# A change to a kernel

A Trainium2 kernel in raw Bass. Each change is traced through the code before it is run; then its result is given, and at the end why.

## The inputs

From the reference program:

~~~python
D_MODEL = 1024
BATCH = 1
SEQ = 512
DEPTH = 2
GRID_W = 64
CTX_LEN = 256
EPS = 1e-6
ROPE_BASE = 10000.0
HEAD_DIM = 64
SWA_HEADS = 6
SWA_KV_HEADS = 2
SWA_WINDOW = 128
SWA_BLOCK = 128
GDN_HEADS = 6
GDN_DK = 64
GDN_DV = 64
GDN_CONV = 5
GDN_CHUNK = 64
MLA_HEADS = 4
MLA_Q_RANK = 192
MLA_KV_RANK = 128
MLA_NOPE = 64
MLA_ROPE = 32
MLA_V = 64
MLA_BLOCK = 128
D_MIX = SWA_HEADS * HEAD_DIM + GDN_HEADS * GDN_DV + MLA_HEADS * MLA_V
GDN_QKV = 2 * GDN_HEADS * GDN_DK + GDN_HEADS * GDN_DV
PROJ_SPLITS = (SWA_HEADS * HEAD_DIM, SWA_KV_HEADS * HEAD_DIM, SWA_KV_HEADS * HEAD_DIM,
               GDN_QKV, GDN_HEADS * GDN_DV, 4 * GDN_HEADS,
               MLA_Q_RANK, MLA_KV_RANK, MLA_ROPE)
D_PROJ = sum(PROJ_SPLITS)
N_EXPERTS = 64
MOE_TOP_K = 8
MOE_GROUPS = 8
MOE_TOPK_GROUPS = 4
D_EXPERT = 256
D_SHARED = 256
ROUTED_SCALE = 2.5
MOE_BLOCK = 128
kernel_name = "hybrid_dit_hymba_swa_gdn_mla_moe"
~~~

The reference program's inputs, by name, type and shape:

~~~text
x: float32 [1, 512, 1024]
c: float32 [1, 1024]
ctx: float32 [1, 256, 1024]
c_ctx: float32 [1024]
ada_w: float32 [2, 1024, 6144]
ada_b: float32 [2, 6144]
mix_norm_pre: float32 [2, 1024]
mix_norm_post: float32 [2, 1024]
ffn_norm_pre: float32 [2, 1024]
ffn_norm_post: float32 [2, 1024]
w_in: float32 [2, 1024, 2552]
w_out: float32 [2, 1024, 1024]
swa_sink: float32 [2, 6]
gdn_conv_w: float32 [2, 5, 1152]
gdn_a_log: float32 [2, 2, 6]
gdn_dt_bias: float32 [2, 2, 6]
gdn_norm_w: float32 [2, 64]
mla_q_norm: float32 [2, 192]
mla_w_uq: float32 [2, 192, 384]
mla_kv_norm: float32 [2, 128]
mla_w_ukv: float32 [2, 128, 512]
router_w: float32 [2, 1024, 64]
router_bias: float32 [2, 64]
expert_w_gate: float32 [2, 64, 1024, 256]
expert_w_up: float32 [2, 64, 1024, 256]
expert_w_down: float32 [2, 64, 256, 1024]
shared_w_gate: float32 [2, 1024, 256]
shared_w_up: float32 [2, 1024, 256]
shared_w_down: float32 [2, 256, 1024]
~~~

## The kernel

This version passes the check below. Parts that the changes do not touch are left out, as marked.

~~~python
import numpy as np
import concourse.bass as bass
from concourse import mybir
from contextlib import ExitStack
F32 = mybir.dt.float32
I32 = mybir.dt.int32
ACT = mybir.ActivationFunctionType
ALU = mybir.AluOpType
AX = mybir.AxisListType
P = 128
D = 1024
DK = D // P
# ... lines 13 to 15 left out
NTOK = NT * P
EPS = 1e-6
GRID_W = 64
SWA_H, SWA_KV, HD = 6, 2, 64
GH = 6
MH, MNOPE, MROPE = 4, 64, 32
MQ = MNOPE + MROPE
QR, KVR = 192, 128
O_K = SWA_H * HD
# ... lines 25 to 37 left out
CHUNK = 64
NLEV = 6
NE, TOPK, DE = 64, 8, 256
NGRP, GSZ, TOPG = 8, 8, 4
# ... lines 42 to 45 left out
def shape_constants():
    parts, at = {}, {}
    i = np.arange(P)
    same = (i[:, None] // CHUNK) == (i[None, :] // CHUNK)
# ... lines 50 to 68 left out
    def rope(dim):
        half = dim // 2
# ... lines 71 to 89 left out
        at[k] = (n, n + v.shape[1])
# ... lines 91 to 97 left out
    at, n = {}, 0
    for k, w in COLS + ROWS:
        at[k] = (n, n + w)
# ... lines 101 to 151 left out
def build(nc, A, out):
    C_AT = shape_constants()[1]
    S_AT, NSMALL = small_layout()
    NCONST = max(b for _, b in C_AT.values())
    dram = lambda name, shape, dt=F32: nc.dram_tensor(name, shape, dt).ap()
# ... lines 157 to 159 left out
    cat_dram = dram("cat", (NTOK, D))
# ... lines 161 to 163 left out
    with outer:
        arena = Arena(outer.enter_context(nc.sbuf_tensor("arena", [P, ARENA_WORDS], F32)), ARENA_WORDS)
        sbuf = arena.take
        psum = outer.enter_context(nc.psum_tensor("psum", [P, 8, 512], F32))
# ... lines 168 to 172 left out
        def cst(name, a=0, b=None):
            lo, hi = C_AT[name]
            return const[:, lo + a:(lo + b if b is not None else hi)]
        def par(l, name, a=0, b=None):
            lo, hi = S_AT[name]
# ... lines 178 to 194 left out
        def phase_modulation():
            NB = 4
            st, S = ExitStack(), Sems(nc, "mod")
            with st:
# ... lines 199 to 205 left out
                with nc.Block() as block:
# ... lines 207 to 215 left out
                    def _(act):
                        act.wait_ge(cond_in, 16)
                        nc.scalar.activation(sc[:, :, :], cc[:, :, :], ACT.Silu).then_inc(silu_done, 1)
                        for b in range(NB):
                            act.wait_ge(prod, b + 1)
                            nc.scalar.copy(row[:, b], psum[:, b, :]).then_inc(row_ready, 1)
# ... lines 222 to 249 left out
        def make_rows(l, tag, kinds, rows):
            st, S = ExitStack(), Sems(nc, f"rows{tag}{l}")
            n_items = 2 * len(kinds)
            with st:
# ... lines 254 to 256 left out
                with nc.Block() as block:
                    @block.vector
                    def _(dve):
# ... lines 260 to 270 left out
                        for n in range(n_items):
                            if n >= 2:
                                dve.wait_ge(bcast, n - 1)
                            nc.vector.tensor_tensor(
                                diag[:, n % 2].rearrange("p (k c) -> p k c", c=P),
                                cst("ident").unsqueeze(1).to_broadcast([P, DK, P]),
                                col[:, n // 2, n % 2].unsqueeze(2).to_broadcast([P, DK, P]), ALU.mult).then_inc(diag_ready, 1)
# ... lines 278 to 306 left out
        def phase_front(l, nq, vb, featroom, lateroom):
# ... lines 308 to 322 left out
            with st:
# ... lines 324 to 351 left out
                prod, out_done, set_up, astep = S("prod"), S("out_done"), S("set_up"), S("astep")
# ... lines 353 to 362 left out
                with nc.Block() as block:
                    @block.sync
                    def _(sp):
# ... lines 366 to 380 left out
                        if l == 0:
                            for b in range(FULL, NBMAX, 8):
                                sp.dma_start(y_dram[b * P:(b + 8) * P, :].rearrange("(b p) d -> p b d", p=P),
                                             const[:, 0:D].unsqueeze(1).to_broadcast([P, 8, D])).then_inc(filled, 16)
# ... lines 385 to 409 left out
                    def _(act):
# ... lines 411 to 415 left out
                        def evict_chan(j, s):
# ... lines 417 to 420 left out
                            nc.scalar.copy(chan[:, j, a:a + w], bank(n, w)).then_inc(out_done, 1)
# ... lines 422 to 426 left out
                        def take_feat(j):
# ... lines 428 to 430 left out
                            nc.scalar.copy(feat[:, :, j * P:(j + 1) * P], flat.rearrange("p (i n) -> p i n", n=P)).then_inc(feat_ready, 1)
                        def evict_tok(i, c):
# ... lines 433 to 435 left out
                            if c == 0:
# ... lines 437 to 441 left out
                                nc.scalar.copy(p_[:, O_CKV:W_PATT], ps[:, W_VB + SWA_KV * HD:]).then_inc(out_done, 1)
                            elif c == 1:
# ... lines 444 to 446 left out
                                nc.scalar.activation(z_[:, 0:Z_A], ps[:, O_K:], ACT.Silu).then_inc(out_done, 1)
                            else:
                                nc.scalar.activation(z_[:, Z_A:], ps[:, 0:GH * HD - Z_A], ACT.Silu).then_inc(z_ready, 1)
                                nc.scalar.copy(p_[:, O_CQ:O_CKV], ps[:, GH * HD - Z_A:]).then_inc(out_done, 1)
# ... lines 451 to 454 left out
                        def take_unit(i):
# ... lines 456 to 459 left out
                            nc.scalar.copy(gkT[:, :, i * P:(i + 1) * P], flat[:, 384:768].rearrange("p (m n) -> p m n", n=P)).then_inc(u_out, 1)
                        def square_latent(i):
                            if i:
                                act.wait_ge(up_done, i)
                            act.wait_ge(out_done, number["tok", i, 2 if asked(i) else 0] + 1)
# ... lines 465 to 468 left out
                        def take_latent(i):
# ... lines 470 to 477 left out
                            nc.scalar.copy(skT[:, sl], psum[:, 0, 3 * P:4 * P]).then_inc(copied1, 1)
                        def take_heads(i):
# ... lines 480 to 483 left out
                            nc.scalar.copy(mkT[0:MQ, :, sl], psum[0:MQ, 1, :].rearrange("p (m n) -> p m n", n=P)).then_inc(copied2, 1)
# ... lines 485 to 529 left out
                    def _(dve):
# ... lines 531 to 559 left out
                        for j in range(NGT):
                            dve.wait_ge(out_done, 2 * j + 2)
# ... lines 562 to 577 left out
                        for i in range(NT):
# ... lines 579 to 581 left out
                            nc.vector.tensor_tensor(v, v, nrm[:, i].unsqueeze(2).to_broadcast([P, 12, HD]), ALU.mult).then_inc(unit_done, 1)
# ... lines 583 to 593 left out
                        for i in range(NT):
                            p_ = patt[:, i % 2]
                            lo = 0 if asked(i) else O_K
# ... lines 597 to 634 left out
                            nc.vector.tensor_copy(km[:, :, MNOPE:MQ], kr[:, :].unsqueeze(1).to_broadcast([P, MH, MROPE])).then_inc(qk_done, 1)
                            dve.wait_ge(qk_done, i + 1)
                    @block.tensor
                    def _(pe):
                        def item(it):
                            kind, a, b = it
                            n = number[it]
                            if n >= 4:
                                pe.wait_ge(out_done, n - 3)
# ... lines 644 to 688 left out
                        def up(i):
# ... lines 690 to 694 left out
                            if asked(i):
                                nc.tensor.matmul(psum[:, 2, 0:MH * MQ], cT[:, 0:P], wuq[:, 0, :], start=True, stop=False)
                                nc.tensor.matmul(psum[:, 2, 0:MH * MQ], cT[0:QR - P, P:2 * P], wuq[0:QR - P, 1, :], start=False, stop=True)
                            nc.tensor.matmul(psum[:, 3, :], cT[:, 2 * P:3 * P], wukv[:, :], start=True, stop=True).then_inc(up_done, 1)
                        def turn_heads(i):
                            pe.wait_ge(qk_done, i + 1)
                            for h in range(MH):
# ... lines 702 to 746 left out
        def phase_attention(l, nq, vb, sqT, skT, mqT, mkT, mv, cat):
            units = []
            for h in range(SWA_H + MH):
                for i in range(nq):
                    swa = h < SWA_H
# ... lines 752 to 758 left out
            NU = len(units)
            blocks = [(0, b) for b in range(4, 12)] + [(1, b) for b in range(4)] if l == 0 else [(1, b) for b in range(4, 12)]
            EVERY = NU // len(blocks)
            OUT, MOD = 6, 7
            st, S = ExitStack(), Sems(nc, f"at{l}")
            with st:
# ... lines 765 to 776 left out
                cat_out = S("cat_out")
                step, scored, nb_done, exp_done, turned, et_done, pv_done, out_done = (
                    S("step"), S("scored"), S("nb_done"), S("exp_done"), S("turned"), S("et_done"), S("pv_done"), S("out_done"))
                sflat = lambda u: psum[:, 2 * (u % 2):2 * (u % 2) + 2, :].rearrange("p b n -> p (b n)")
                span = lambda un: (512 - P * len(un[3]), 512 + CTXN)
                tflat = psum[:, 4:6, :].rearrange("p b n -> p (b n)")
                with nc.Block() as block:
                    @block.sync
                    def _(sp):
                        for n, (ml, b) in enumerate(blocks):
# ... lines 787 to 796 stand in the diff
                            h, i, swa, local, keys = units[u]
                            if u >= 2:
                                pe.wait_ge(exp_done, u - 1)
                            if swa:
                                g, j = h // 3, h % 3
                                q, k = sqT[:, j, i * P:(i + 1) * P], kz[:, g]
                            else:
                                q, k = mqT[0:MQ, h - SWA_H, i * P:(i + 1) * P], mkT[0:MQ, h - SWA_H, :]
# ... lines 805 to 814 left out
                        def values(u):
                            h, i, swa, local, keys = units[u]
                            pe.wait_ge(et_done, u + 1)
                            if u:
                                pe.wait_ge(out_done, u)
                            for c, kt in enumerate(keys):
                                v = vb[:, kt, (h // 3) * HD:(h // 3 + 1) * HD] if swa else mv[:, kt, h - SWA_H, :]
# ... lines 822 to 836 left out
                        for u in range(NU):
                            n, at = u // EVERY, u % EVERY
                            if u + 1 < NU:
# ... lines 840 to 847 left out
                        values(NU - 1)
                    @block.vector
                    def _(dve):
# ... lines 851 to 876 left out
                        def write(u):
                            h, i = units[u][0:2]
                            c = h * HD if h < SWA_H else (SWA_H + GH + h - SWA_H) * HD
                            dve.wait_ge(pv_done, u + 1)
                            nc.vector.tensor_scalar(cat[:, i, c:c + HD], psum[:, OUT, (u % 2) * HD:(u % 2 + 1) * HD], den[:, u % 4:u % 4 + 1], None,
                                                    ALU.mult).then_inc(out_done, 1)
                            dve.wait_ge(out_done, u + 1)
# ... lines 884 to 886 left out
                        for u in range(NU):
# ... lines 888 to 896 left out
                        if NU >= 2:
                            write(NU - 2)
                        norm(NU - 1)
                        write(NU - 1)
                    @block.scalar
                    def _(act):
# ... lines 903 to 914 left out
                        for g in range(SWA_KV):
                            nc.scalar.copy(kz[64 * g:64 * g + 64, g], skT[64 * g:64 * g + 64, :]).then_inc(kz_ready, 1)
                        for u in range(min(2, NU)):
                            exps(u)
                        for u in range(NU):
# ... lines 920 to 923 left out
                            nc.scalar.copy(ET[:, u % 2, 0:n], tflat[:, 0:n]).then_inc(et_done, 1)
                            m = u // EVERY
                            if m < len(blocks) and u % EVERY == 1:
# ... lines 927 to 929 left out
                                nc.scalar.copy(row[:, :], psum[:, MOD, :]).then_inc(row_ready, 1)
                            if u + 2 < NU:
                                exps(u + 2)
                S.end()
        def phase_gdn_prepare(l, vb, feat, gqT, gkT, U, WT, QT, IT, KO, gS):
            st, S = ExitStack(), Sems(nc, f"gp{l}")
            H2 = 2 * GH
            B0 = SWA_KV * HD
            GW = GH * CHUNK
            LAST = NLEV - 1
# ... lines 940 to 945 stand in the diff
                g = sbuf(st, "g", [P, NT, H2])
                na = sbuf(st, "na", [P, H2])
                gc = sbuf(st, "gc", [P, NT, H2])
                nb = sbuf(st, "nbg", [P, NT, H2])
                eg = sbuf(st, "eg", [P, NT, H2])
                ek = sbuf(st, "ek", [P, NT, H2])
                step, astep, g_ready, sums, gc_ready, eg_ready = (
                    S("step"), S("astep"), S("g_ready"), S("sums"), S("gc_ready"), S("eg_ready"))
# ... lines 954 to 959 stand in the diff
                    [S(f"{name}{c}") for c in range(4)] for name in ("x_prod", "x_done", "dt_prod", "dt_done", "tr_done", "d_done")]
                half = lambda r: slice(64 * r, 64 * r + 64)
                chain = lambda G, d: 2 * (G % 2) + d
                nth = lambda G, v: LAST * (G // 2) + v
                blk = lambda q, m: slice((3 * q + m) * CHUNK, (3 * q + m + 1) * CHUNK)
                v6 = lambda ap: ap.rearrange("p (b n) -> p b n", n=CHUNK)
                b6 = lambda ap: ap.unsqueeze(1).to_broadcast([P, GH, CHUNK])
# ... lines 967 to 972 stand in the diff
                        live = [(G, a + 1)] if G < NT else []
                        if G and a < 2:
                            live.append((G - 1, a + 4))
                        slots.append((G, a, live))
                with nc.Block() as block:
                    @block.scalar
                    def _(act):
# ... lines 980 to 992 left out
                        def gates(H):
                            for d in range(2):
                                act.wait_ge(rowed, 2 * H + d + 1)
                                nc.scalar.activation(KO[:, H, d], psum[:, d, 0:GW], ACT.Exp).then_inc(exp_done, 1)
                        def take_q(H):
                            for d in range(2):
                                act.wait_ge(q_turned, 2 * H + d + 1)
                                nc.scalar.copy(QT[:, H, d], psum[:, d, 0:GW]).then_inc(q_copied, 1)
                        def take_inverse(G, v):
                            for d in range(2):
                                c = chain(G, d)
                                act.wait_ge(tr_done[c], nth(G, v) + 1)
                                nc.scalar.copy(U[:, G, d], psum[:, 4 + c, 0:GW]).then_inc(d_done[c], 1)
                        def tail(G):
                            for d in range(2):
                                act.wait_ge(u_prod, 2 * G + d + 1)
                                nc.scalar.copy(U[:, G, d], psum[:, 4 + chain(G, d), 0:GW]).then_inc(u_copied, 1)
                            act.wait_ge(wt_prod, 2 * G + 2)
# ... lines 1011 to 1016 stand in the diff
                        for G, a, live in slots:
                            if a == 0 and G + 1 < NT:
# ... lines 1019 to 1024 stand in the diff
                                    take_inverse(T, v)
                            if a == 2 and G + 1 < NT:
                                take_inverse(G + 1, 0)
                    @block.gpsimd
                    def _(pool):
                        def scaled(out_, src, sc, i, d):
                            return nc.gpsimd.tensor_tensor(out_.rearrange("p (h e) -> p h e", e=HD), src.rearrange("p (h e) -> p h e", e=HD),
                                                           sc[:, i, d * GH:(d + 1) * GH].unsqueeze(2).to_broadcast([P, GH, HD]), ALU.mult)
                        def per_head(t, i, d):
                            return t[:, i, d * GH:(d + 1) * GH].rearrange("p (m q) -> p q m", q=2).unsqueeze(3).to_broadcast([P, 2, 3, CHUNK])
                        qmn = lambda ap: ap.rearrange("p (q m n) -> p q m n", q=2, m=3)
                        wide = lambda ap: ap.unsqueeze(1).unsqueeze(1).to_broadcast([P, 2, 3, CHUNK])
                        def exponents(H):
                            for d in range(2):
                                nc.gpsimd.tensor_tensor(qmn(KO[:, H, d]), wide(cst("reach", d * CHUNK, (d + 1) * CHUNK)),
                                                        per_head(g, H, d), ALU.mult).then_inc(trig_done, 1)
                                nc.gpsimd.tensor_tensor(qmn(U[:, H, d]), wide(cst("beyond", d * CHUNK, (d + 1) * CHUNK)),
# ... lines 1042 to 1044 left out
                                scaled(QT[:, H, d], feat[:, H, 0:GH * HD], eg, H, d).then_inc(qe_done, 1)
                        def first_level(H):
                            for d in range(2):
                                n = 2 * H + d
                                pool.wait_ge(lt_done, n + 1)
# ... lines 1050 to 1057 stand in the diff
                                n = 2 * H + d
                                if H >= 2:
                                    pool.wait_ge(wt_prod, n - 3)
                                scaled(kg[:, H % 2, d], feat[:, H, GH * HD:2 * GH * HD], eg, H, d).then_inc(kg_done, 1)
                                pool.wait_ge(it_done, n + 1)
# ... lines 1063 to 1075 left out
                    def _(pe):
# ... lines 1077 to 1082 left out
                        for r in range(2):
                            last = nc.tensor.matmul(psum[:, 2 + r, 0:NT * H2], cst("half", r * P, (r + 1) * P), gv, start=True, stop=True)
# ... lines 1085 to 1087 left out
                        def gate_rows(H):
                            for d in range(2):
# ... lines 1090 to 1092 left out
                                nc.tensor.matmul(psum[:, d, 0:GW], cst("chunk"), KO[:, H, d], start=True, stop=False)
                                nc.tensor.matmul(psum[:, d, 0:GW], cst("ident"), U[:, H, d], start=False, stop=True).then_inc(rowed, 1)
                        def products(H):
# ... lines 1096 to 1099 left out
                            for f, other in ((0, gkT), (1, gqT)):
                                for m in range(3):
                                    for q in range(2):
                                        for r in range(2):
                                            sl = slice(H * P + 64 * r, H * P + 64 * r + 64)
                                            last = nc.tensor.matmul(psum[half(r), 2 + q, (3 * f + m) * CHUNK:(3 * f + m + 1) * CHUNK],
                                                                    gkT[half(q), m, sl], other[half(q), m, sl], start=True, stop=True)
                            last.then_inc(kk_done, 1)
                        def turn_q(H):
                            for d in range(2):
                                n = 2 * H + d
                                pe.wait_ge(qe_done, n + 1)
                                pe.wait_ge(exp_done, n + 1)
                                for k in range(3):
                                    last = nc.tensor.transpose(psum[:, d, k * P:(k + 1) * P], QT[:, H, d, k * P:(k + 1) * P], cst("ident"))
# ... lines 1115 to 1127 stand in the diff
                                pe.wait_ge(x_done[c], nth(G, v - 1) + 1)
                                for m, q in heads:
                                    for r in range(2):
                                        b = blk(q, m)
                                        last = nc.tensor.matmul(psum[half(r), 4 + c, b], X[half(r), c, b], DT[half(r), G % 3, d, b], start=True, stop=True)
# ... lines 1133 to 1159 stand in the diff
                                for m, q in heads:
# ... lines 1161 to 1167 stand in the diff
                        turn_q(0)
                        turn_inverse(0, 0)
                        for G, a, live in slots:
# ... lines 1171 to 1176 stand in the diff
                                products(G + 1)
                            if a == 2 and G:
                                solve(G - 1)
                            for T, v in live:
                                correct(T, v)
                            if front:
                                turn_q(G + 1)
                            for T, v in live:
                                if v < LAST:
# ... lines 1186 to 1189 left out
                    def _(dve):
                        ch = Chain(dve, step)
                        ch(nc.vector.tensor_scalar(sp_[:, :, 0:H2], vb[:, :, B0:B0 + H2], -1.0, None, ALU.mult))
                        ch(nc.vector.tensor_tensor(sp_[:, :, H2:2 * H2], vb[:, :, B0 + H2:B0 + 2 * H2],
                                                   par(l, "dt_bias").unsqueeze(1).to_broadcast([P, NT, H2]), ALU.add))
                        dve.wait_ge(astep, 4)
                        ch(nc.vector.scalar_tensor_tensor(out=sp_[:, :, :], in0=sp_[:, :, :], scalar=0.0, in1=tmp[:, :, :], op0=ALU.max, op1=ALU.add))
                        nc.vector.scalar_tensor_tensor(out=g[:, :, :], in0=sp_[:, :, H2:2 * H2], scalar=-1.0,
                                                       in1=na[:, :].unsqueeze(1).to_broadcast([P, NT, H2]),
# ... lines 1199 to 1206 left out
                        def gated(H):
                            dve.wait_ge(kk_done, H + 1)
                            for d in range(2):
                                dve.wait_ge(exp_done, 2 * H + d + 1)
                                nc.vector.tensor_tensor(two(WT[:, H, d]), psum[:, 2:4, 0:192], two(KO[:, H, d]), ALU.mult).then_inc(lt_done, 1)
                                nc.vector.tensor_tensor(two(IT[:, H, d]), psum[:, 2:4, 192:384], two(KO[:, H, d]), ALU.mult).then_inc(it_done, 1)
                        def mask(G, v):
                            for d in range(2):
                                c = chain(G, d)
                                lo = (d * NLEV + v) * CHUNK
                                dve.wait_ge(x_prod[c], nth(G, v - 1) + 1)
                                nc.vector.tensor_tensor(v6(X[:, c]), v6(psum[:, 4 + c, 0:GW]), b6(cst("level", lo, lo + CHUNK)), ALU.mult).then_inc(x_done[c], 1)
                        def update(G, v):
                            for d in range(2):
                                c = chain(G, d)
                                dve.wait_ge(dt_prod[c], nth(G, v - 1) + 1)
                                nc.vector.tensor_tensor(DT[:, G % 3, d], DT[:, G % 3, d], psum[:, 4 + c, 0:GW], ALU.subtract).then_inc(dt_done[c], 1)
                        gated(0)
                        for G, a, live in slots:
# ... lines 1226 to 1229 left out
                            for T, v in live:
                                if v == 1:
                                    dve.wait_ge(dt1_done, 2 * T + 2)
                                update(T, v)
                S.end()
        def load_cat(sp, i, ct, sz, c_in):
            for a, b in ((0, SWA_H * HD), ((SWA_H + GH) * HD, D)):
                sp.dma_start(ct[:, i % 2, a:b], cat_dram[i * P:(i + 1) * P, a:b]).then_inc(c_in[i % 2], 16)
            sp.dma_start(sz[:, i % 2], gate_dram[i * P:(i + 1) * P, :]).then_inc(c_in[i % 2], 16)
        def phase_gdn_scan(l, nq, U, WT, QT, IT, KO, gS, ob, wo, ct, sz, w_in, c_in):
            NCC, NCL = CTXN // CHUNK, SEQ // CHUNK
# ... lines 1241 to 1243 left out
            half = lambda r: slice(64 * r, 64 * r + 64)
# ... lines 1245 to 1249 left out
            with st:
# ... lines 1251 to 1259 left out
                with nc.Block() as block:
# ... lines 1261 to 1267 left out
                    def _(pool):
                        nc.gpsimd.memset(state[:, :, :], 0.0).then_inc(zeroed, 1)
                        nc.gpsimd.memset(decayed[:, :, :], 0.0).then_inc(zeroed, 1)
                        for t in range(NSTEP):
                            if t:
                                for d in range(2):
                                    pool.wait_ge(s_done, 2 * (t - 1) + d + 1)
                                    i, r = orders[d][t] // 2, orders[d][t] % 2
                                    nc.gpsimd.tensor_tensor(decayed[:, d].rearrange("p (m e) -> p m e", e=HD),
                                                            state[:, d].rearrange("p (m e) -> p m e", e=HD),
                                                            gS[:, i, r, d].unsqueeze(2).to_broadcast([P, 3, HD]), ALU.mult).then_inc(dec_done, 1)
                            if t and wanted[t - 1] and second_visit(t - 1):
                                pool.wait_ge(dec_done, 2 * t)
                                pool.wait_ge(o_copied, 2 * n_out[t])
                                for d in range(2):
                                    i, r = orders[d][t - 1] // 2, orders[d][t - 1] % 2
                                    nc.gpsimd.tensor_tensor(ob[half(r), i], ob[half(r), i], late[half(r), t % 2], ALU.add).then_inc(added, 1)
# ... lines 1285 to 1287 left out
                        for d in range(2):
                            i, r = orders[d][NSTEP - 1] // 2, orders[d][NSTEP - 1] % 2
                            nc.gpsimd.tensor_tensor(ob[half(r), i], ob[half(r), i], late[half(r), NSTEP % 2], ALU.add).then_inc(added, 1)
                    @block.tensor
                    def _(pe):
                        pe.wait_ge(zeroed, 2)
                        for t in range(NSTEP):
                            at = [(d, orders[d][t] // 2, orders[d][t] % 2) for d in range(2)]
                            for d, i, r in at:
                                if t:
                                    pe.wait_ge(s_done, 2 * (t - 1) + d + 1)
                                for m in range(3):
                                    for q in range(2):
                                        col = slice(m * P + 64 * r, m * P + 64 * r + 64)
                                        last = nc.tensor.matmul(psum[half(r), q, m * HD:(m + 1) * HD], WT[half(q), i, d, col],
                                                                state[half(q), d, m * HD:(m + 1) * HD], start=True, stop=True)
                                last.then_inc(ws_done, 1)
                            if wanted[t]:
                                pe.wait_ge(o_copied, 2 * n_out[t])
                                for m in range(3):
                                    for q in range(2):
                                        for d, i, r in at:
                                            col = slice(m * P + 64 * r, m * P + 64 * r + 64)
                                            last = nc.tensor.matmul(psum[half(r), 2 + 2 * d + q, m * P:m * P + HD], QT[half(q), i, d, col],
                                                                    state[half(q), d, m * HD:(m + 1) * HD], start=(m == 0), stop=False)
                                last.then_inc(qs_done, 1)
                            for d, i, r in at:
                                pe.wait_ge(vn_done, 2 * t + d + 1)
                                for m in range(3):
                                    for q in range(2):
                                        h = 2 * m + q
                                        last = nc.tensor.matmul(psum[half(q), 6 + d, m * HD:(m + 1) * HD], KO[half(r), i, d, h * HD:(h + 1) * HD],
                                                                vn[half(r), h * HD:(h + 1) * HD], start=True, stop=True)
                                last.then_inc(sv_done, 1)
                            if wanted[t]:
                                pe.wait_ge(qs_done, n_out[t] + 1)
                                for m in range(3):
                                    for q in range(2):
                                        for d, i, r in at:
                                            h = 2 * m + q
                                            last = nc.tensor.matmul(psum[half(r), 2 + 2 * d + q, m * P:m * P + HD], IT[half(r), i, d, (3 * q + m) * CHUNK:(3 * q + m + 1) * CHUNK],
# ... lines 1329 to 1331 left out
                    def _(dve):
                        dve.wait_ge(zeroed, 2)
                        for t in range(NSTEP):
                            at = [(d, orders[d][t] // 2, orders[d][t] % 2) for d in range(2)]
                            for d, i, r in at:
# ... lines 1337 to 1339 left out
                                nc.vector.tensor_tensor(hq(vn[half(r), :]), hq(U[half(r), i, d]), me(psum[half(r), 0:2, 0:3 * HD]), ALU.subtract).then_inc(vn_done, 1)
# ... lines 1341 to 1346 left out
                    def _(act):
                        for t in range(NSTEP):
# ... lines 1349 to 1353 left out
                            for d in range(2):
                                i, r = orders[d][t] // 2, orders[d][t] % 2
                                dst = late[half(r), (t + 1) % 2] if second_visit(t) else ob[half(r), i]
                                nc.scalar.copy(hq(dst), psum[half(r), 2 + 2 * d:4 + 2 * d, :].rearrange("p q (m n) -> p q m n", n=P)[:, :, 0:3, 0:HD]).then_inc(o_copied, 1)
# ... lines 1358 to 1365 left out
        def phase_tail(l, nq, ob, W, dest, wk, idx, plan, route_keep, xg, gathered, xT, xT_ready, sz, w_in, c_in, T):
            st, S = ExitStack(), Sems(nc, f"tl{l}")
            S.all.extend(T.all)
            GW = GH * HD
# ... lines 1370 to 1377 left out
            with st:
# ... lines 1379 to 1436 left out
                with nc.Block() as block:
# ... lines 1438 to 1496 left out
                    def _(act):
# ... lines 1498 to 1502 left out
                        def take_cat(i):
# ... lines 1504 to 1506 left out
                            nc.scalar.copy(two(cT[:, i % 2]), psum[:, 0:2, :]).then_inc(cT_ready, 1)
# ... lines 1508 to 1516 left out
                        def take_h(i):
                            act.wait_ge(turned_c, i + 1)
                            act.dma_start(h2_dram[i * P:(i + 1) * P, :], hh[:, i % 2]).then_inc(h_out[i % 2], 16)
                            nc.scalar.copy(two(hT[:, i]), psum[:, 6:8, :]).then_inc(hT_ready, 1)
# ... lines 1521 to 1523 left out
                        def gate_shared(t):
# ... lines 1525 to 1528 left out
                            nc.scalar.copy(su_[:, t % 2], psum[:, 2 + t % 2, DE:2 * DE]).then_inc(up_done, 1)
                        def take_hidden(t):
# ... lines 1531 to 1533 left out
                            nc.scalar.copy(hTe[:, t % 2], psum[:, 7, 0:DE]).then_inc(hTe_ready, 1)
                        def take_shared(t):
# ... lines 1536 to 1541 left out
                            nc.scalar.copy(two(yb[:, r]), psum[:, 4:6, :]).then_inc(yb_ready, 1)
# ... lines 1543 to 1547 left out
                        def take_row(n):
                            j, s = spreads[n]
                            act.wait_ge(spread_done, n + 1)
                            nc.scalar.copy(two(rows[:, j, s]), psum[:, 4 + 2 * (n % 2):6 + 2 * (n % 2), :]).then_inc(row_copied, 1)
# ... lines 1552 to 1583 left out
                        for r in range(2):
                            act.wait_ge(first_turned, r + 1)
                            nc.scalar.copy(two(xT[:, r]), psum[:, 0:2, :]).then_inc(xT_ready, 1)
# ... lines 1587 to 1654 left out
                                last = nc.tensor.matmul(psum[:, 0, i * NE:(i + 1) * NE], cst("before") if j == i else cst("ones"), M[:, j],
                                                        start=(j == 0), stop=(j == i))
# ... lines 1657 to 1730 left out
                    def _(dve):
# ... lines 1732 to 1735 left out
                        def gate(i):
# ... lines 1737 to 1743 left out
                            V.tensor_tensor(hv(ct[:, i % 2, SWA_H * HD:(SWA_H + GH) * HD]), hv(sz[:, i % 2]),
                                            r1[:, i].unsqueeze(2).to_broadcast([P, GH, HD]), ALU.mult).then_inc(cat_ready, 1)
# ... lines 1746 to 1763 left out
                        def choose(i):
# ... lines 1765 to 1773 left out
                            other = gs[:, :].unsqueeze(1).to_broadcast([P, NGRP, NGRP])
# ... lines 1775 to 1793 left out
                        def diagonal(n):
# ... lines 1795 to 1797 left out
                            V.tensor_tensor(hh[:, n % 2].rearrange("p (k c) -> p k c", c=P), cst("ident").unsqueeze(1).to_broadcast([P, DK, P]),
                                            col[:, j, s].unsqueeze(2).to_broadcast([P, DK, P]), ALU.mult).then_inc(diag_ready, 1)
# ... lines 1800 to 1835 left out
                        V.tensor_tensor(sel[:, :, :], pos, tmpe[:, :].unsqueeze(1).to_broadcast([P, nq, NE]), ALU.add).then_inc(pos_taken, 1)
# ... lines 1837 to 1853 left out
                        for i in range(nq):
# ... lines 1855 to 1858 left out
                            V.tensor_tensor(bo[i % 2], cst("iota")[:, 0:NB].unsqueeze(1).to_broadcast([P, TOPK, NB]),
                                            b8[:, i].unsqueeze(2).to_broadcast([P, TOPK, NB]), ALU.is_equal).then_inc(same_ready, 1)
# ... lines 1861 to 1878 left out
        def phase_experts(l, nq, W, idx, plan, xs, ys, wk, route_keep, xg, gathered, xT, xT_ready):
# ... lines 1880 to 1882 left out
            with st:
# ... lines 1884 to 1898 left out
                with nc.Block() as block:
# ... lines 1900 to 1986 left out
                    def _(act):
                        def take_x(r):
                            nc.scalar.copy(xT[:, r].rearrange("p (b n) -> p b n", b=2), psum[:, 0:2, :]).then_inc(xT_ready, 1)
# ... lines 1990 to 1994 left out
                        with act.Fori(0, NB // 2) as i:
                            with act.If(pairs > i):
# ... lines 1997 to 2002 left out
                                for r in range(2):
# ... lines 2004 to 2006 left out
                                    nc.scalar.copy(yb[:, r, 0:512], psum[:, LEFT[r], :]).then_inc(ys_ready, 1)
# ... lines 2008 to 2010 left out
                        for r in range(2):
                            act.wait_ge(y_out[r], 16 * pairs + 16)
                            nc.scalar.copy(sg[:, r, 0:2], yb[:, r, 0:2]).then_inc(stores_done, 1)
# ... lines 2014 to 2043 left out
        def phase_combine(l, nq, dest, wk, xs, ys):
# ... lines 2045 to 2049 left out
            with st:
# ... lines 2051 to 2065 left out
                with nc.Block() as block:
# ... lines 2067 to 2095 left out
                    def _(act):
# ... lines 2097 to 2104 left out
                        for s in range(NS):
                            act.wait_ge(spread, s + 1)
                            nc.scalar.copy(rows[:, s].rearrange("p (c n) -> p c n", c=2), psum[:, 4 + 2 * s:6 + 2 * s, :]).then_inc(rows_ready, 1)
# ... lines 2108 to 2135 left out
                    def _(dve):
# ... lines 2137 to 2139 left out
                        for s in range(NS):
                            nc.vector.tensor_tensor(diag[:, s].rearrange("p (k c) -> p k c", c=P),
                                                    cst("ident").unsqueeze(1).to_broadcast([P, DK, P]),
                                                    col[:, s].unsqueeze(2).to_broadcast([P, DK, P]), ALU.mult).then_inc(diag_ready, 1)
# ... lines 2144 to 2177 left out
        def mixer(l, nq, outer_st):
            keep, feats, att = ExitStack(), ExitStack(), ExitStack()
            with keep:
                gS = sbuf(keep, "gS", [P, NT, 2, 2, 3])
                w0 = max(b for a, b in arena.used) + NT * GH * HD
                with feats:
                    featroom = sbuf(feats, "featroom", [P, NT * GCH + 6 * NTOK])
                    vb = sbuf(feats, "vb", [P, NT, W_VB])
                    with att:
                        lateroom = sbuf(att, "lateroom", [P, (4 + 2 * MH) * NTOK + NT * MH * HD])
                        feat, gqT, gkT, sqT, skT, mqT, mkT, mv = phase_front(l, nq, vb, featroom, lateroom)
                        cat = sbuf(att, "cat", [P, nq, D])
# ... lines 2190 to 2192 left out
                    U, WT, QT, IT, KO = [room(NT, 2, GH * HD) for _ in range(5)]
# ... lines 2194 to 2240 left out
    I = {k: _np.asarray(v) for k, v in inputs.items()}
# ... lines 2242 to 2283 left out
~~~

## The check

Each version is built for the chip and then run in the instruction-level simulator with its race detector on. The run must end, and the outputs must be finite and agree with the reference within bounds. A version can fail by a data race, a semaphore race, a deadlock, NaN or inf, wrong values, a read of memory that it has not written, or a refusal by the build. The simulator fills memory that was never written with NaN and refuses most reads of bytes that still belong to an earlier tile.

## Change 1, to the kernel above

~~~diff
--- before.py
+++ after.py
@@ -787,10 +787,11 @@
                             if n >= 2:
                                 sp.wait_ge(mod_prod, n - 1)
                             sp.dma_start(wa[:, n % 2], A["ada"][ml * 12 + b]).then_inc(wa_in[n % 2], 16)
-                        sp.wait_ge(out_done, NU)
-                        for a, b in ((0, SWA_H * HD), ((SWA_H + GH) * HD, D)):
-                            sp.dma_start(cat_dram[0:nq * P, a:b].rearrange("(i p) n -> p i n", p=P), cat[:, :, a:b]).then_inc(cat_out, 16)
-                        sp.wait_ge(cat_out, 32)
+                        for h in range(SWA_H + MH):
+                            sp.wait_ge(out_done, (h + 1) * nq)
+                            a = h * HD if h < SWA_H else (SWA_H + GH + h - SWA_H) * HD
+                            sp.dma_start(cat_dram[0:nq * P, a:a + HD].rearrange("(i p) n -> p i n", p=P), cat[:, :, a:a + HD]).then_inc(cat_out, 16)
+                        sp.wait_ge(cat_out, 16 * (SWA_H + MH))
                     @block.tensor
                     def _(pe):
                         def score(u):
@@ -940,6 +941,7 @@
             with st:
                 X = sbuf(st, "Xl", [P, 4, GW])
                 DT = sbuf(st, "DT", [P, 3, 2, GW])
+                DN = sbuf(st, "DN", [P, 2, GW])
                 kg = sbuf(st, "kg", [P, 2, 2, GW])
                 sp_ = sbuf(st, "softplus", [P, NT, 2 * H2])
                 tmp = sbuf(st, "softtmp", [P, NT, 2 * H2])
@@ -954,6 +956,7 @@
                 trig_done, rowed, exp_done, kk_done, lt_done, it_done, qe_done, q_turned, q_copied, ko_done, kg_done = (
                     S("trig_done"), S("rowed"), S("exp_done"), S("kk_done"), S("lt_done"), S("it_done"), S("qe_done"),
                     S("q_turned"), S("q_copied"), S("ko_done"), S("kg_done"))
+                moved, move_copied = S("moved"), S("move_copied")
                 masked, dt1_done, u_prod, wt_prod, u_copied, wt_copied = (
                     S("masked"), S("dt1_done"), S("u_prod"), S("wt_prod"), S("u_copied"), S("wt_copied"))
                 x_prod, x_done, dt_prod, dt_done, tr_done, d_done = [
@@ -967,6 +970,8 @@
                 two = lambda ap: ap.rearrange("p (q x) -> p q x", q=2)
                 flat = lambda ap: ap.rearrange("p i h -> p (i h)")
                 heads = [(m, q) for m in range(3) for q in range(2)]
+                other = lambda d, r: half(r if d == 0 else 1 - r)
+                DTN = lambda G, d: DT[:, G % 3, 0] if d == 0 else DN[:, G % 2]
                 slots = []
                 for G in range(NT + 1):
                     for a in range(3):
@@ -1011,6 +1016,9 @@
                             for d in range(2):
                                 nc.scalar.copy(WT[:, G, d].rearrange("p (m r c) -> p r m c", r=2, c=CHUNK),
                                                psum[:, 2:4, 192 * d:192 * d + 192].rearrange("p r (m c) -> p r m c", c=CHUNK)).then_inc(wt_copied, 1)
+                        def take_moved(G):
+                            act.wait_ge(moved, G + 1)
+                            nc.scalar.copy(DN[:, G % 2], psum[:, 4 + chain(G, 1), 0:GW]).then_inc(move_copied, 1)
                         gates(0)
                         take_q(0)
                         take_inverse(0, 0)
@@ -1019,6 +1027,7 @@
                                 gates(G + 1)
                                 take_q(G + 1)
                             if a == 2 and G:
+                                take_moved(G - 1)
                                 tail(G - 1)
                             for T, v in live:
                                 if v < LAST:
@@ -1050,8 +1059,15 @@
                                 if H >= 3:
                                     pool.wait_ge(wt_prod, 2 * (H - 3) + d + 1)
                                 lo = (1 - d) * NLEV * CHUNK
-                                nc.gpsimd.tensor_tensor(v6(DT[:, H % 3, d]), v6(WT[:, H, d]), b6(cst("level", lo, lo + CHUNK)), ALU.mult).then_inc(masked, 1)
-                                pool.wait_ge(masked, n + 1)
+                                if d == 0:
+                                    nc.gpsimd.tensor_tensor(v6(DT[:, H % 3, d]), v6(WT[:, H, d]), b6(cst("level", lo, lo + CHUNK)), ALU.mult).then_inc(masked, 1)
+                                    pool.wait_ge(masked, 3 * H + 1)
+                                else:
+                                    pool.wait_ge(dt1_done, 2 * H + 1)
+                                    for r in range(2):
+                                        level = cst("level", lo, lo + CHUNK)[half(r)].unsqueeze(1).to_broadcast([CHUNK, GH, CHUNK])
+                                        nc.gpsimd.tensor_tensor(v6(DT[other(d, r), H % 3, d]), v6(WT[half(r), H, d]), level, ALU.mult).then_inc(masked, 1)
+                                        pool.wait_ge(masked, 3 * H + 2 + r)
                                 nc.gpsimd.tensor_tensor(v6(DT[:, H % 3, d]), b6(cst("unit")), v6(DT[:, H % 3, d]), ALU.subtract).then_inc(dt1_done, 1)
                         def keys(H):
                             for d in range(2):
@@ -1115,13 +1131,15 @@
                                 last.then_inc(q_turned, 1)
                         def lower(G, v):
                             for d in range(2):
-                                c = chain(G, d)
-                                pe.wait_ge(d_done[c], nth(G, v - 1) + 1)
-                                for m, q in heads:
+                                pe.wait_ge(d_done[chain(G, d)], nth(G, v - 1) + 1)
+                            for m, q in heads:
+                                b = blk(q, m)
+                                for d in range(2):
+                                    c = chain(G, d)
                                     for r in range(2):
-                                        b = blk(q, m)
-                                        last = nc.tensor.matmul(psum[half(r), 4 + c, b], WT[half(r), G, d, b], U[half(r), G, d, b], start=True, stop=True)
-                                last.then_inc(x_prod[c], 1)
+                                        last = nc.tensor.matmul(psum[other(d, r), 4 + c, b], WT[half(r), G, d, b], U[half(r), G, d, b], start=True, stop=True)
+                                    if (m, q) == heads[-1]:
+                                        last.then_inc(x_prod[c], 1)
                         def correct(G, v):
                             for d in range(2):
                                 c = chain(G, d)
@@ -1133,27 +1151,40 @@
                                 last.then_inc(dt_prod[c], 1)
                         def turn_inverse(G, v):
                             for d in range(2):
-                                c = chain(G, d)
                                 if v:
-                                    pe.wait_ge(dt_done[c], nth(G, v - 1) + 1)
+                                    pe.wait_ge(dt_done[chain(G, d)], nth(G, v - 1) + 1)
                                 else:
                                     pe.wait_ge(dt1_done, 2 * G + d + 1)
                                     if G >= 2:
                                         pe.wait_ge(u_copied, 2 * (G - 2) + d + 1)
-                                for m, q in heads:
+                            for m, q in heads:
+                                b = blk(q, m)
+                                for d in range(2):
+                                    c = chain(G, d)
                                     for r in range(2):
-                                        b = blk(q, m)
-                                        last = nc.tensor.matmul(psum[half(r), 4 + c, b], DT[half(r), G % 3, d, b], cst("unit")[half(r)], start=True, stop=True)
-                                last.then_inc(tr_done[c], 1)
+                                        last = nc.tensor.matmul(psum[half(r), 4 + c, b], DT[other(d, r), G % 3, d, b], cst("unit")[other(d, r)], start=True, stop=True)
+                                    if (m, q) == heads[-1]:
+                                        last.then_inc(tr_done[c], 1)
+                        def move_back(G):
+                            c = chain(G, 1)
+                            pe.wait_ge(dt_done[c], nth(G, LAST - 1) + 1)
+                            for m, q in heads:
+                                for r in range(2):
+                                    b = blk(q, m)
+                                    last = nc.tensor.matmul(psum[half(r), 4 + c, b], cst("unit")[other(1, r)], DT[other(1, r), G % 3, 1, b], start=True, stop=True)
+                            last.then_inc(moved, 1)
                         def solve(G):
                             pe.wait_ge(it_done, 2 * min(G + 3, NT))
                             for d in range(2):
                                 c = chain(G, d)
-                                pe.wait_ge(dt_done[c], nth(G, LAST - 1) + 1)
+                                if d == 0:
+                                    pe.wait_ge(dt_done[c], nth(G, LAST - 1) + 1)
+                                else:
+                                    pe.wait_ge(move_copied, G + 1)
                                 for m, q in heads:
                                     h = 2 * m + q
                                     for r in range(2):
-                                        last = nc.tensor.matmul(psum[half(r), 4 + c, h * HD:(h + 1) * HD], DT[half(r), G % 3, d, blk(q, m)],
+                                        last = nc.tensor.matmul(psum[half(r), 4 + c, h * HD:(h + 1) * HD], DTN(G, d)[half(r), blk(q, m)],
                                                                 feat[half(r), G, (2 * GH + h) * HD:(2 * GH + h + 1) * HD], start=True, stop=True)
                                 last.then_inc(u_prod, 1)
                                 pe.wait_ge(kg_done, 2 * G + d + 1)
@@ -1161,7 +1192,7 @@
                                     h = 2 * m + q
                                     for r in range(2):
                                         last = nc.tensor.matmul(psum[half(q), 2 + r, 192 * d + m * HD:192 * d + (m + 1) * HD],
-                                                                kg[half(r), G % 2, d, h * HD:(h + 1) * HD], DT[half(r), G % 3, d, blk(q, m)], start=True, stop=True)
+                                                                kg[half(r), G % 2, d, h * HD:(h + 1) * HD], DTN(G, d)[half(r), blk(q, m)], start=True, stop=True)
                                 last.then_inc(wt_prod, 1)
                         gate_rows(0)
                         products(0)
@@ -1171,6 +1202,8 @@
                             front = a == 0 and G + 1 < NT
                             if front:
                                 gate_rows(G + 1)
+                            if a == 2 and G:
+                                move_back(G - 1)
                             for T, v in live:
                                 lower(T, v)
                             if front:
~~~

### Trace

1. The hunks, in order.
- Attention, sync queue: the `cat` store is split per head; `out_done`, `cat_out`, `cat_dram`.
- New `DN` [P, 2, GW]; semaphores `moved`, `move_copied`; helpers `other`, `DTN`.
- Scalar `take_moved(G)`: bank `4 + chain(G, 1)` to `DN[:, G % 2]`, called before `tail(G - 1)`.
- GpSimd `first_level`: d = 1 writes `DT` with partition halves swapped; `masked` counts 3 per H.
- `lower`, `turn_inverse`: d loops interleaved, output or operand halves swapped for d = 1.
- New `move_back`, called before the `lower` calls of slot a = 2; `solve` reads `DTN` after `move_copied`.

2. The `cat` store. Units run h-major, so u = h·nq + i, and `write(u)` raises `out_done` to u + 1 and waits on it before the next write. `out_done >= (h + 1) * nq` covers head h; the last wait is 10·nq = NU. Columns: h = 5 gives 320:384, h = 6 gives 768:832, h = 9 gives 960:1024. Later vector writes touch other columns. Ten DMAs share `cat_out`, and only the full 160 is waited on, so no partial count can meet it.

3. The name `other`. `products` has `for f, other in ((0, gkT), (1, gqT))`, which binds a local of that function; the lambda seen by `lower` is untouched.

4. `masked` and `dt1_done` on GpSimd. H = 0: d = 0 raises 1, waits 1; d = 1 raises 2, waits 2, raises 3, waits 3. H = 1 waits 4, 5, 6, matching 3H+1 and 3H+2+r. Each wait directly follows its increment. `dt1_done >= 2H + 1` is met by the d = 0 subtract just issued. The subtract of d = 1 reads both halves after the wait for 3H+3. Any other waiter on `masked` would lie in the lines left out.

5. Is `DT[:, H % 3, 1]` free when rewritten? The guard is `wt_prod >= 2(H-3) + 2`. The last reader of that slice is now `move_back(H-3)`. `solve(H-3)` waits `move_copied`, which follows `moved`, before the d = 1 matmuls that raise `wt_prod`. The guard still covers it.

6. Is the cross-half GpSimd operand legal? For r = 0 both inputs, `WT[half(0)]` and `level`, start at partition 0 and the output starts at 64; r = 1 is the reverse. The inputs share a start partition, so the refusal NCC_IBIR297 that the Trainium skill, "VectorE: DVE Perf Modes", gives for differing input starts does not apply. The skill describes each Q7 core as working on its own 16 partitions and does not say whether an output 64 partitions away is refused. This stays open as a build risk.

7. Values, d = 1. With `DT` halves swapped, `turn_inverse` contracts `DT[other(1, r)]` with `unit[other(1, r)]` into `psum[half(r)]`, so `U` holds the natural layout. `lower` reads natural `WT`, `U` and writes `psum[other(1, r)]`, so `X[:, c]` is swapped. `mask` multiplies all 128 partitions by `level`, the subtract uses full `unit`; both need the constants equal in both halves. Their construction is left out; width CHUNK and the old use `cst("unit")[half(r)]` as an identity for either r fix `unit`, and `level` masks a chunk-local pattern. `correct` pairs swapped `X` with swapped `DT`, and `update` subtracts into swapped `DT`. `move_back` computes unitᵀ·`DT[other]` into `psum[half(r)]`, the natural layout, all six blocks, 0:384. The algebra holds.

8. Bank `4 + c` around `move_back(G-1)`. Slots: (G,0) carries (G,1),(G-1,4); (G,1) carries (G,2),(G-1,5); (G,2) carries (G,3). The last bank user is `update(G-1, 5)`, raising `dt_done[c]` to nth(G-1, 4) + 1 = 5·((G-1)//2) + 5: 5 for tiles 0 and 1, 10 for tile 2. `move_back` waits exactly that. `solve` d = 1 overwrites the bank only after `move_copied >= G + 1`. G = 1: tile 0 uses banks 4, 5; `lower(1, 3)` uses 6, 7; the move uses 5, the solve d = 0 uses 4. No two engines meet in one bank.

9. `DN` reuse. `take_moved(G)` overwrites `DN[:, G % 2]`, read by `solve(G-2)`, which raises `wt_prod` to 2G-2. The scalar `tail(G-2)` waits `wt_prod >= 2(G-2) + 2` earlier in the same stream, so the wait precedes the copy. The first reads follow `move_copied`; `DN` is fully written by the copy.

10. Hoisted waits and deadlock. `lower` needs `d_done` of both chains, raised by `take_inverse`, which needs only earlier `tr_done`. In slot (G,2) the scalar order is `take_moved`, `tail`, `take_inverse`; the tensor order is `move_back`, `lower(G,3)`, `solve`. `lower(G,3)` needs `take_inverse(G,2)` from slot (G,1), before `take_moved`. `move_back` needs vector work of slot (G,1) only. The increments on `x_prod` and `tr_done` sit on each chain's last matmul, and matmuls complete in program order per the Trainium skill, "TensorE: Matmul & The Clock Gate". No cycle appears.

11. Row tiles sharing a bank. The Trainium skill, "PSUM — Partial Sum Buffer", states that two TensorE writes from different row tiles of one tiling mode into one bank × quadrant collide unless synchronised. The row tile is the operands' start partition. In the old `lower` and `turn_inverse`, rows 0-63 always wrote partitions 0-63 of bank `4 + c`, rows 64-127 partitions 64-127.

12. Inside the new `lower`, per head: rows 0→bank c0 low, rows 64→c0 high, rows 0→c1 high, rows 64→c1 low. Within the call each bank half has one row tile. Across calls, bank c1 low is written from rows 64 by `turn_inverse`, `lower` and `move_back`, but from rows 0 by `correct` and `solve`.

13. Is each switch of row tile on bank c1 ordered by a semaphore? `turn_inverse`→`lower`: same rows for... correction: `turn_inverse` writes `psum[half(r)]` from rows `other(1, r)` and `lower` writes `psum[other(1, r)]` from rows `half(r)`; both map rows 64 to low, and `d_done` lies between. `lower`→`correct`: `x_done[c]` follows `x_prod[c]`. `correct`→`turn_inverse` or `move_back`: `dt_done[c]` follows `dt_prod[c]`. `move_back`→`solve`: `move_copied`. `solve`→`turn_inverse(G+2, 0)`: `u_copied >= 2G + 2` follows `u_prod`. Every switch passes through another engine's completion.

14. `U[:, G, d]` and `WT[:, G, d]`, rewritten by `tail(G)`. Their readers, `lower(G, 5)` and the split GpSimd mask, precede `dt_done` and so `u_prod`. Space grows by 2·384·4 = 3072 bytes; the arena total cannot be formed from the printed lines.

15. Weighing. No race, count mismatch or cycle was found. Open are the GpSimd write across partition halves (step 6), possible refusal, and the arena room. The riskiest new access is the scalar read of bank `4 + chain(G, 1)` between `move_back` and `solve`, closed by `act.wait_ge(moved, G + 1)` and `pe.wait_ge(move_copied, G + 1)`. The version is expected to pass, with a build refusal the likeliest alternative.

Verdict before the run: it passes the check (chance of passing: 66 in 100).

### Result

The version passed the check. It also gave the right result on a Trainium2 chip.

## Why change 1 passed

A near version failed with a data race:

~~~text
RaceCondition: Serialization hazard (Pool instruction with Q7 core 4 writing SBUF partitions 64-79 then Pool instruction with Q7 core 0 writing SBUF partitions 64-79): the earlier instruction is Pool instruction #35 and engine Pool is only synchronized with Pool instructions through #34 when the current instruction issues; two Q7 cores both reading, or both writing, the same 16 SBUF partitions at the same time can corrupt data and hang the Pool engine (seen on trn2 hardware). Make the Pool engine wait for the earlier instruction's completion before it issues the current one.
Earlier instruction:
[cut]
~~~

From that version to this one:

~~~diff
--- before.py
+++ after.py
@@ -1064,4 +1064,5 @@
                                     pool.wait_ge(masked, 3 * H + 1)
                                 else:
+                                    pool.wait_ge(dt1_done, 2 * H + 1)
                                     for r in range(2):
                                         level = cst("level", lo, lo + CHUNK)[half(r)].unsqueeze(1).to_broadcast([CHUNK, GH, CHUNK])
~~~

The weakest place is the d = 1 branch of `first_level`, where GpSimd reads `WT[half(r), H, d]` and writes `DT[other(d, r), H % 3, d]`. For r = 0 the inputs lie on partitions 0-63 and the output on 64-127, so, as the message shows, Q7 core 0 writes partitions 64-79, which core 4 writes in an ordinary full-width instruction.

The Pool instruction just before it is the d = 0 subtract over all 128 partitions of `DT[:, H % 3, 0]`, which raises `dt1_done`. The bytes differ, yet the near version failed with core 4 and then core 0 writing partitions 64-79; #35 is that subtract: it is the only Pool instruction between `pool.wait_ge(masked, 3 * H + 1)`, which covers the mask before it (#34), and the swapped write. `pool.wait_ge(dt1_done, 2 * H + 1)` holds the swapped write until it completes (1 for H = 0, 3 for H = 1). The `masked` waits at 3H+2 and 3H+3 do the same for the r = 1 write and the closing subtract.

The deciding rule comes from the message: two Q7 cores must not both read, or both write, the same 16 partitions at once. The Trainium skill, "GPSIMD Engine Reference", states that consecutive Pool instructions are no barrier between cores, shown for a read after another core's write. The old full-width mask kept each core on its own partitions. The near version on a chip: not run.

The trace in hindsight. Step 6 took each Q7 core as tied to 16 fixed partitions, which is false: the cores are counted from each operand's start partition, so core k handles partitions start+16k to start+16k+15. Steps 8, 9 and 13 closed the PSUM and `DN` risks. The place nearest to failing was not recognised: step 4 counted the `dt1_done` wait only as satisfiable, and step 6 treated the cross-half GpSimd write only as a possible refusal, never as two Q7 cores on the same partitions. Step 15 therefore named the wrong access as riskiest.

Step 7 inferred, without seeing their construction, that `level` and `unit` are equal in both halves; steps 4 and 14 left out-of-view waiters and the arena total open. The pass, with the right result on a chip, settles these and the refusal doubt of step 6.

To carry over. When a GpSimd instruction is changed so that its output starts on other partitions than its inputs, check that it waits for the completion of the Pool instruction before it, and that the next one waits for it, even where the bytes are disjoint.
